# A change to a kernel

A Trainium2 kernel in raw Bass. Each change is traced through the code before it is run; then its result is given, and at the end why.

## The inputs

From the reference program:

~~~python
D_MODEL = 1024
BATCH = 1
SEQ = 128
DEPTH = 2
DEC_BATCH = 1
DEC_SEQ = 512
PAST_LEN = 256
GRID_W = 64
MLA_HEADS = D_MODEL // 128
MLA_NOPE = 64
MLA_ROPE = 32
MLA_V = 64
MLA_Q_RANK = 384
MLA_KV_RANK = 256
ROPE_BASE = 10000.0
Q_BLOCK = 128
HG_HEADS = D_MODEL // 256
HG_DK = 64
HG_DV = 64
HG_CHUNK = 16
HG_Z_CLIP = 60.0
MASK_NEG = -1e30
RW_HEADS = D_MODEL // 256
RW_HD = 64
RW_W_RANK = 64
RW_A_RANK = 64
RW_G_RANK = 128
RW_GN_EPS = 64e-5
N_EXPERTS = 16
EXPERT_FF = 1024
EC_FACTOR = 2
MLA_WIDTH = MLA_HEADS * MLA_V
HG_KW = HG_HEADS * HG_DK
HG_WIDTH = HG_HEADS * HG_DV
RW_WIDTH = RW_HEADS * RW_HD
MIX_WIDTH = MLA_WIDTH + HG_WIDTH + RW_WIDTH
MLA_COLS = MLA_Q_RANK + MLA_KV_RANK + MLA_ROPE
HG_COLS = 3 * HG_KW + 2 * HG_WIDTH
RW_COLS = 3 * RW_WIDTH + 2 * RW_W_RANK + 2 * RW_A_RANK + RW_G_RANK
IN_COLS = MLA_COLS + HG_COLS + RW_COLS
DEEPNORM_ALPHA = (2 * DEPTH) ** 0.25
DEEPNORM_BETA = (8 * DEPTH) ** -0.25
LN_EPS = 1e-5
RMS_EPS = 1e-6
~~~

The reference program's inputs, by name, type and shape:

~~~text
x_prompt: float32 [1, 128, 1024]
x_sample: float32 [1, 512, 1024]
cache_ckv: float32 [1, 2, 256, 256]
cache_krope: float32 [1, 2, 256, 32]
state_hgrn: float32 [1, 2, 2, 4, 64, 64]
state_rwkv: float32 [1, 2, 2, 4, 64, 64]
c: float32 [1, 1024]
c_ctx: float32 [1024]
ada_w: float32 [2, 1024, 6144]
ada_b: float32 [2, 6144]
w_in: float32 [2, 1024, 3104]
mla_q_norm: float32 [2, 384]
mla_w_uq: float32 [2, 384, 768]
mla_kv_norm: float32 [2, 256]
mla_w_ukv: float32 [2, 256, 1024]
hg_lb_logits: float32 [2, 2, 256]
hg_norm: float32 [2, 256]
rw_mu: float32 [2, 2, 1152]
rw_w0: float32 [2, 2, 256]
rw_w2: float32 [2, 2, 64, 256]
rw_a0: float32 [2, 2, 256]
rw_a2: float32 [2, 2, 64, 256]
rw_g2: float32 [2, 128, 256]
rw_k_k: float32 [2, 256]
rw_k_a: float32 [2, 256]
rw_r_k: float32 [2, 256]
rw_gn_w: float32 [2, 256]
rw_gn_b: float32 [2, 256]
w_out: float32 [2, 1024, 1024]
ln_g: float32 [2, 2, 1024]
ln_b: float32 [2, 2, 1024]
router: float32 [2, 1024, 16]
ex_w1: float32 [2, 16, 1024, 1024]
ex_w3: float32 [2, 16, 1024, 1024]
ex_w2: float32 [2, 16, 1024, 1024]
~~~

## The kernel

This version passes the check below. Parts that the changes do not touch are left out, as marked.

~~~python
from contextlib import ExitStack
import numpy as np
import concourse.bass as bass
from concourse import mybir
F32 = mybir.dt.float32
U32 = mybir.dt.uint32
ALU = mybir.AluOpType
ACT = mybir.ActivationFunctionType
AX = mybir.AxisListType.X
P = 128
DEPTH, DM, NPR, NSM = 2, 1024, 128, 512
NTOK = NPR + NSM
# ... lines 13 to 20 left out
HH, HD = 4, 64
HG0 = MLA_COLS
RW0 = HG0 + 5 * HH * HD
NRW = 9
NE, FF = 16, 1024
CAPS, CAPP = 2 * NSM // NE, 2 * NPR // NE
CAP = CAPS + CAPP
WIDE = 96
ORDER = (((0, CAPS, 0, 1), (CAPS, CAP, CAPS, 0)), ((0, CAPS, WIDE - CAPS, 1), (CAPS, CAP, 0, 0)))
C = 64
NCH = NTOK // C
# ... lines 32 to 35 left out
PAD = NTOK + 3
TOKC = MLA_COLS + HH * HD
HGT = 6
WRING = 6
def pad_at(n):
    return n + 1 + (n >= NPR)
# ... lines 42 to 88 left out
PC = {}
# ... lines 90 to 92 left out
    PC[_name] = _n
    _n += _w
NPC = _n
def layout(i):
    f = lambda n: np.asarray(i[n])
    cols = lambda a: a.reshape(DEPTH, -1, P).transpose(0, 2, 1)
# ... lines 99 to 132 left out
class Chain:
    def __init__(self, eng, sem, at=0):
        self.eng, self.sem, self.n = eng, sem, at
    def add(self, ins):
        self.n += 1
        ins.then_inc(self.sem, 1)
        return self.n
    def join(self):
        self.eng.wait_ge(self.sem, self.n)
    def link(self, ins):
        self.add(ins)
        self.join()
def program(nc, d, o, taps=(), depth=DEPTH, stop=99):
    ctx = ExitStack()
    used = []
    with ctx:
# ... lines 149 to 168 left out
        pcol = sb("pcol_sb", [P, NPC])
        prow = sb("prow_sb", [P, 3, 256])
        eps = sb("eps_sb", [P, 3])
        arena = sb("arena", [P, ARENA])
# ... lines 173 to 175 left out
        def part(at, *shape, rows=P, dt=F32):
            n = int(np.prod(shape))
            v = arena[0:rows, at:at + n]
            if dt != F32:
                v = v.bitcast(dt)
            if len(shape) > 1:
                names = "abcdef"[:len(shape)]
                v = v.rearrange(f"p ({' '.join(names)}) -> p {' '.join(names)}", **dict(zip(names, shape)))
            return v, at + n
        hT, a0 = part(0, KD, NTOK)
        mixT = hT
        hgT, a1 = part(a0, HGT, NTOK)
        rwT, a2 = part(a1, NRW, PAD)
# ... lines 189 to 192 left out
        def chain(kind, eng):
            c = Chain(eng, chains[kind], count[kind])
            return c
        def done(kind, c):
            count[kind] = c.n
        S = {n: sem(n) for n in ("ld_const", "tap", "st_y")}
# ... lines 199 to 258 left out
        e.scT, e.lball, e.lb, e.oml, e.modc, e.pcol = scT, lball, lb, oml, modc, pcol
        e.prow, e.eps, e.ps, e.mod_d, e.h2_d, e.part = prow, eps, ps, mod_d, h2_d, part
        e.hT, e.mixT, e.hgT, e.rwT, e.tok, e.gT, e.a0 = hT, mixT, hgT, rwT, tok, gT, a0
        e.a1, e.a2, e.FREE, e.chains, e.count, e.chain = a1, a2, FREE, chains, count, chain
        e.done = done
# ... lines 264 to 299 left out
def phase_modulation(e):
    nc, d, l, S = e.nc, e.d, e.l, e.S
# ... lines 302 to 308 left out
    with nc.Block() as block:
        @block.sync
        def _(sp):
# ... lines 312 to 318 left out
            sp.dma_start(e.pcol[:, :], d["pcol"][l]).then_inc(S["ld_par"], 16)
# ... lines 320 to 357 left out
def phase_project(e):
    nc, d, l, S, ps = e.nc, e.d, e.l, e.S, e.ps
# ... lines 360 to 367 left out
    with nc.Block() as block:
# ... lines 369 to 402 left out
        def place(n):
            kind, a, b = groups[n]
            if kind == "T":
                c0, c1 = (NPR, NTOK) if b else (0, NPR)
                if a < HGT:
                    dst = e.hgT[:, a, c0:c1]
                elif a < HGT + NRW:
                    dst = e.rwT[:, a - HGT, pad_at(c0):pad_at(c0) + c1 - c0]
                else:
                    dst = e.gT[:, a - HGT - NRW, c0:c1]
# ... lines 413 to 417 left out
        def _(act):
            for n in range(0, len(groups), 2):
                act.wait_ge(S["pj_ps"], n + 1)
                kind, a, b = groups[n]
                if kind == "x":
                    g = 1 if a else 0
                    for k in range(4):
                        kk = 4 * b + k
                        i = nc.scalar.activation(e.hT[:, kk, a * P:(a + 1) * P], ps[:, n % 8, k * P:(k + 1) * P], ACT.Identity,
                                                 bias=e.modc[:, g, 0, kk:kk + 1], scale=e.modc[:, g, 1, kk:kk + 1])
                else:
                    dst, src = place(n)
                    i = nc.scalar.activation(dst, src, ACT.Copy)
                i.then_inc(S["pj_act"], 1)
        @block.vector
        def _(dve):
            v = e.chain("dve", dve)
            for col in (0, pad_at(NPR) - 1, PAD - 1):
                v.add(nc.vector.memset(e.rwT[:, :, col:col + 1], 0.0))
# ... lines 437 to 449 left out
            e.done("dve", v)
ATTENTION_SEMS = (
    "st_cache", "ld_mla", "q_norm", "kv_norm", "rms", "tq_ps", "tq_ev", "tk_ps", "tk_ev", "v_ps", "v_ev", "krot_ps",
    "k_rope0", "k_rope", "qk_ps", "qk_free", "sc_ps", "sc_neg", "sc_exp", "pt_ps", "pt_sb", "pv_ps", "pv_o", "mo_ps",
    "mo_ev",
)
def phase_attention(e):
    nc, d, o, l, S, ps, tok = e.nc, e.d, e.o, e.l, e.S, e.ps, e.tok
    NKEY = NTOK + PAST
# ... lines 459 to 462 left out
    cqT, z = e.part(z, 3, NTOK)
# ... lines 464 to 466 left out
    QT, z = e.part(z, 2, NTOK, rows=QK)
    Kh, z = e.part(z, 2, NKEY, rows=QK)
# ... lines 469 to 471 left out
    negm, z = e.part(z, NH * TILES)
    rsum, z = e.part(z, NH * TILES)
    rinv, z = e.part(z, NH * TILES)
    assert z <= ARENA
# ... lines 476 to 481 stand in the diff
    proj = ("q_grid", "rot", "q_ctx", "k_grid", "k_rest")
    with nc.Block() as block:
        @block.sync
        def _(sp):
# ... lines 486 to 494 left out
        def head_product(pe, h, g):
# ... lines 496 to 502 left out
            if kind in ("q_grid", "q_ctx"):
                c0, c1 = (NPR, NTOK) if kind == "q_grid" else (0, NPR)
# ... lines 505 to 507 left out
            elif kind == "rot":
                i = nc.tensor.matmul(ps[NOPE:QK, 7, :], e.rot[NOPE:QK, :], QT[NOPE:QK, b, NPR:NTOK], start=True, stop=True)
            else:
                c0, c1 = (NPR + PAST, NKEY) if kind == "k_grid" else (0, NPR + PAST)
# ... lines 512 to 515 left out
        def keys(t):
            return (0, NPR) if t == 0 else (NPR, NKEY)
        @block.tensor
        def _(pe):
# ... lines 520 to 547 left out
            nc.tensor.matmul(ps[NOPE:QK, 6, :], e.rot[NOPE:QK, :], Kh[NOPE:QK, 0, NPR + PAST:], start=True, stop=True
# ... lines 549 to 553 left out
            def scores(i):
                h, t = units[i]
                if t == 0:
                    pe.wait_ge(S["qk_free"], 5 * (h + 1))
                    pe.wait_ge(S["k_rope"], 1)
# ... lines 559 to 581 left out
            for i, (h, t) in enumerate(units):
# ... lines 583 to 586 left out
                if i == 1:
                    pe.wait_ge(S["k_rope"], 1)
# ... lines 589 to 608 left out
        def _(act):
            a = e.chain("act", act)
# ... lines 611 to 614 left out
            a.add(nc.scalar.activation(st[:, 0:TILES], st[:, 0:TILES], ACT.Sqrt, bias=e.eps[:, 0:1], scale=1.0 / QR))
            nc.scalar.activation(st[:, TILES:], st[:, TILES:], ACT.Sqrt, bias=e.eps[:, 0:1], scale=1.0 / KVR).then_inc(S["rms"], 1)
            for t in range(TILES):
                act.wait_ge(S["tq_ps"], t + 1)
                for k in range(3):
                    m = nc.scalar.activation(cqT[:, k, t * P:(t + 1) * P], ps[:, 2 * (t % 4), k * P:(k + 1) * P], ACT.Copy,
                                             scale=e.pcol[:, PC["qn"] + k:PC["qn"] + k + 1])
                m.then_inc(S["tq_ev"], 1)
            for t in range(KT):
                act.wait_ge(S["v_ps"], t + 1)
                nc.scalar.activation(V[:, t, :], ps[:, t % 4, :], ACT.Copy).then_inc(S["v_ev"], 1)
            def head_evacuate(h, g):
# ... lines 627 to 630 left out
                if kind[0] == "q":
                    c0, c1 = (NPR, NTOK) if kind == "q_grid" else (0, NPR)
                    m = nc.scalar.activation(QT[:, b, c0:c1], ps[0:QK, 7, 0:c1 - c0], ACT.Copy)
                else:
                    c0, c1 = (NPR + PAST, NKEY) if kind == "k_grid" else (0, NPR + PAST)
                    m = nc.scalar.activation(Kh[0:NOPE, b, c0:c1], ps[0:NOPE, 7, 0:c1 - c0], ACT.Copy)
                m.then_inc(S["qk_free"], 1)
            def exponent(i):
# ... lines 639 to 644 left out
                nc.scalar.activation(pr[:, i % 2, 0:c1 - c0], sc[:, 0:c1 - c0], ACT.Exp, bias=negm[:, i:i + 1], scale=SCALE,
# ... lines 646 to 654 left out
            for t in range(TILES):
                act.wait_ge(S["mo_ps"], t + 1)
                nc.scalar.activation(e.mixT[:, 0:4, t * P:(t + 1) * P], ps[:, t % 4, :].rearrange("p (k n) -> p k n", k=4),
                                     ACT.Copy).then_inc(S["mo_ev"], 1)
            e.done("act", a)
        @block.gpsimd
# ... lines 661 to 666 stand in the diff
            dve.wait_ge(S["rms"], 1)
            v.link(nc.vector.reciprocal(st[:, :], st[:, :]))
            for t in range(TILES):
                nc.vector.tensor_scalar(tok[:, t, 0:QR], tok[:, t, 0:QR], st[:, t:t + 1], None, ALU.mult).then_inc(S["q_norm"], 1)
            for t in range(TILES):
                nc.vector.scalar_tensor_tensor(tok[:, t, QR:QR + KVR], tok[:, t, QR:QR + KVR], st[:, TILES + t:TILES + t + 1],
                                               e.prow[:, 0, :], ALU.mult, ALU.mult).then_inc(S["kv_norm"], 1)
            for t in range(KT):
                dve.wait_ge(S["tk_ps"], t + 1)
                at = 0 if t == 0 else (NPR + PAST + (t - 1) * P if t < TILES else NPR + (t - TILES) * P)
# ... lines 677 to 679 left out
            g0 = NPR + PAST
            v.join()
# ... lines 682 to 685 left out
            def rotate(h):
# ... lines 687 to 692 left out
                v.link(nc.vector.tensor_tensor(QT[NOPE:QK, b, NPR:NTOK], QT[NOPE:QK, b, NPR:NTOK], e.rope[NOPE:QK, 0, :], ALU.mult))
                nc.vector.tensor_tensor(QT[NOPE:QK, b, NPR:NTOK], QT[NOPE:QK, b, NPR:NTOK], r1, ALU.add).then_inc(S["qk_free"], 1)
# ... lines 695 to 724 left out
            e.done("dve", v)
HGRN_SEMS = (
    "st_state", "ld_hg", "hg_mask", "hg_zero", "hg_s0", "hg_q", "hg_z", "hg_e", "hg_prep", "hg_kl0", "lv0", "lv1", "at_ps", "at_sb",
    "oh_ps", "ou_sb", "kr_ps", "kr_sb", "kv_ps", "st_new", "hg_state", "hg_g", "hg_o", "hg_sq", "hg_ss", "hg_rt", "hg_on",
)
def phase_hgrn(e):
    nc, d, o, l, S, ps, tok = e.nc, e.d, e.o, e.l, e.S, e.ps, e.tok
# ... lines 732 to 734 left out
    qz = e.mixT[:, 4:8, :].rearrange("p (a b) n -> p a b n", a=2)
    oT = tok[:, :, 0:2 * P].rearrange("p t (a n) -> p t a n", a=2)
    vcol = MLA_COLS
    kT, z = e.part(e.FREE, 4, NTOK)
# ... lines 739 to 745 stand in the diff
        v, z = e.part(z, 2, P); Rb.append(v)
        v, z = e.part(z, 2, P); KRt.append(v)
        v, z = e.part(z, 2, 2, 2, HD); Sst.append(v)
    Sfin, z = e.part(z, 2, 2, HD)
# ... lines 750 to 752 left out
    assert z <= ARENA, z
    sq = kT[:, 0:2, :].rearrange("p a n -> p (a n)").rearrange("p (t a n) -> p t a n", t=TILES, a=2)
    rs = kT[:, 2:4, :]
    og = am[:, 0, 0:2 * NTOK].rearrange("p (a n) -> p a n", a=2)
    units = [(0, 0), (0, 1), (1, 0), (4, 1), (2, 0), (3, 1), (3, 0), (2, 1), (4, 0), (1, 1)]
    U = len(units)
    last = ((4, 0), (1, 1))
    NG = 5
# ... lines 761 to 767 stand in the diff
        c.add(eng.tensor_copy(Pd, f[:, 2 * dr:2 * dr + 2, cols]))
        c.link(eng.memset(Rd, 1.0))
        yield
        near, far = (0, 1) if dr == 0 else (1, 0)
        for j in range(LV):
            h = 1 << j
            n = P // (2 * h)
            for a in range(2):
                c.add(eng.tensor_tensor(
                    QL[dr][:, j, a].rearrange("p b (n h) -> p b n h", h=h),
                    qz[:, a, :, cols].rearrange("p b (n s h) -> p b n s h", s=2, h=h)[:, :, :, far, :],
                    halves(Pd, h, far)[:, a:a + 1].to_broadcast([P, 2, n, h]), ALU.mult))
                yield
            if j:
                c.add(eng.tensor_tensor(halves(KL[dr][:, j - 1], h, near), halves(k, h, near), halves(Rd, h, near), ALU.mult))
                yield
            c.join()
            edge = h - 1 if dr == 0 else 0
            c.link(eng.tensor_tensor(halves(Rd, h, near), halves(Rd, h, near),
                                     halves(Pd, h, far)[:, :, :, edge:edge + 1].to_broadcast([P, 2, n, h]), ALU.mult))
            yield
# ... lines 789 to 800 stand in the diff
    with nc.Block() as block:
        @block.sync
        def _(sp):
            e.clear_last(sp)
            sp.dma_start(hgf, d["hgf"]).then_inc(S["hg_mask"], 16)
            sp.wait_ge(S["hg_s0"], 1)
            for dr in range(2):
                for b in range(2):
                    sp.dma_start(Sst[dr][b * HD:(b + 1) * HD, 1, :, b, :],
# ... lines 810 to 816 left out
        def _(act):
            a = e.chain("act", act)
            for i, (c0, c1) in enumerate(parts):
                act.wait_ge(S["hg_z"], i + 1)
                a.add(nc.scalar.activation(kT[:, :, c0:c1], f[:, :, c0:c1], ACT.Sigmoid, scale=-1.0))
                a.join()
# ... lines 823 to 828 left out
                a.join()
                nc.scalar.activation(q[:, :, c0:c1], q[:, :, c0:c1], ACT.Silu).then_inc(S["hg_q"], 1)
            for u, (t, dr) in enumerate(units):
                if (t, dr) in last:
                    continue
                act.wait_ge(S["kr_ps"], u + 1)
                if u >= 2:
                    act.wait_ge(S["kv_ps"], u - 1)
                nc.scalar.activation(KRt[dr], ps[:, 7, 0:2 * P].rearrange("p (a b) -> p a b", a=2), ACT.Copy
# ... lines 838 to 841 left out
            for p in range(2):
                act.wait_ge(S["hg_ss"], p + 1)
                nc.scalar.activation(rs[:, p, :], ps[:, 2 * p:2 * p + 2, :].rearrange("p a b -> p (a b)")[:, 0:NTOK], ACT.Sqrt,
                                     bias=e.eps[:, 0:1], scale=1.0 / HD).then_inc(S["hg_rt"], 1)
            e.done("act", a)
        @block.gpsimd
        def _(pool):
            c = e.chain("pool", pool)
# ... lines 850 to 852 left out
            c.join()
            k = 0
            for u, (t, dr) in enumerate(units):
                if dr == 0:
                    continue
                if k < 2:
                    pool.wait_ge(S["hg_prep"], k + 1)
# ... lines 860 to 866 stand in the diff
                pool.wait_ge(S["lv1"], k)
            e.done("pool", c)
        @block.tensor
        def _(pe):
            def scores(u):
                t, dr = units[u]
                cols = slice(t * P, (t + 1) * P)
                def level(hp, j, dst):
                    nc_k = kT[:, 2 * dr + hp, cols] if j == 1 else KL[dr][:, j - 2, hp, :]
                    return nc.tensor.matmul(dst, nc_k, QL[dr][:, j - 1, hp].rearrange("p b n -> p (b n)"), start=True, stop=True)
                pe.wait_ge(S[f"lv{dr}"], u // 2 + 1)
                for g in range(NG):
                    if u:
                        pe.wait_ge(S["at_sb"], NG * (u - 1) + g + 1)
                    if g < 4:
                        two = ps[:, g, :].rearrange("p (b n) -> p b n", b=2)
                        if g % 2 == 0:
                            nc.tensor.matmul(two[:, :, 0:P], kT[:, 2 * dr + g // 2, cols], qz[:, g // 2, :, cols], start=True, stop=True)
# ... lines 885 to 889 left out
                    else:
                        for hp in range(2):
                            m = level(hp, LV, ps[:, g, hp * P:(hp + 1) * P])
                    m.then_inc(S["at_ps"], 1)
            def out(u):
# ... lines 895 to 898 left out
                if t:
                    if k == 1:
                        pe.wait_ge(S["ld_hg"], 64)
                    else:
                        pe.wait_ge(S["st_new"], u - 1)
# ... lines 904 to 910 stand in the diff
                        r = slice(b * HD, (b + 1) * HD)
                        h = 2 * hp + b
                        vals = tok[:, t, vcol + h * HD:vcol + (h + 1) * HD]
                        at = 2 * hp * 512 + b * 256
                        nc.tensor.matmul(whole[r], vals, am[:, u % 2, at:at + P], start=t == 0, stop=False)
                        for j in range(1, LV + 1):
                            hf = 1 << (j - 1)
                            at = (2 * hp * 512 + b * 256 + P + (j - 1) * HP if j <= 2 else
                                  (2 * hp + 1) * 512 + b * 256 + (j - 3) * HP if j < LV else 4 * 512 + h * HP)
                            m = nc.tensor.matmul(whole[r].rearrange("p (n s h) -> p n s h", s=2, h=hf)[:, :, 1 - dr, :], vals,
                                                 am[:, u % 2, at:at + HP], start=False, stop=j == LV)
                m.then_inc(S["oh_ps"], 1)
            for u, (t, dr) in enumerate(units):
                scores(u)
                if (t, dr) not in last:
# ... lines 926 to 929 left out
                    m.then_inc(S["kr_ps"], 1)
                if u:
                    out(u - 1)
                if (t, dr) not in last:
                    pe.wait_ge(S["kr_sb"], u + 1)
                    for hh in range(HH):
# ... lines 936 to 946 left out
        def _(dve):
            v = e.chain("dve", dve)
            for c0, c1 in parts:
                nc.vector.tensor_scalar(f[:, :, c0:c1], f[:, :, c0:c1], 60.0, -60.0, ALU.min, ALU.max).then_inc(S["hg_z"], 1)
                if c0 == 0:
                    for dr in range(2):
                        v.add(nc.vector.memset(Sst[dr], 0.0))
                    v.join()
                    dve.sem_inc(S["hg_s0"], 1)
            def prepare(i):
# ... lines 957 to 960 left out
                    v.add(nc.vector.tensor_scalar(kT[:, c, c0:c1], kT[:, c, c0:c1], e.oml[:, c:c + 1], None, ALU.mult))
                v.join()
                dve.sem_inc(S["hg_prep"], 1)
            def run_levels(u):
                if u < 4:
# ... lines 966 to 972 stand in the diff
            def collect(u):
                t, dr = units[u]
                dve.wait_ge(S["oh_ps"], u + 1)
                src = ps[:, 5 + u % 2, 0:2 * P].rearrange("p (a n) -> p a n", a=2)
# ... lines 977 to 981 left out
            def state(u):
# ... lines 983 to 987 left out
                if t == 0:
                    v.link(nc.vector.tensor_copy(Sfin[:, dr], src))
                    dve.sem_inc(S["hg_state"], 1)
                else:
                    dve.wait_ge(S["ld_hg"], 64)
                    for a in range(2):
                        for b in range(2):
                            r = slice(b * HD, (b + 1) * HD)
                            v.add(nc.vector.scalar_tensor_tensor(Sst[dr][r, (k + 1) % 2, a, b], Sst[dr][r, k % 2, a, b],
                                                                 Ft[r, u, a:a + 1], src[r, a], ALU.mult, ALU.add))
                    v.join()
                dve.sem_inc(S["st_new"], 1)
# ... lines 1000 to 1005 left out
            for u, (t, dr) in enumerate(units):
                for g in range(NG):
                    dve.wait_ge(S["at_ps"], NG * u + g + 1)
                    if g == 0 and u >= 2:
                        dve.wait_ge(S["oh_ps"], u - 1)
# ... lines 1011 to 1029 left out
            dve.sem_inc(S["hg_o"], 1)
            dve.wait_ge(S["hg_g"], 1)
            tiled = lambda a: a.rearrange("p (t n) -> p t n", t=TILES)
            for p in range(2):
                v.add(nc.vector.scalar_tensor_tensor(tiled(og[:, p, :]), tiled(e.gT[:, p, :]), e.pcol[:, PC["hn"] + p:PC["hn"] + p + 1],
                                                     oT[:, :, p, :], ALU.mult, ALU.mult))
            for p in range(2):
                dve.wait_ge(S["hg_rt"], p + 1)
                v.link(nc.vector.reciprocal(rs[:, p, :], rs[:, p, :]))
# ... lines 1039 to 1045 stand in the diff
    "ro_ev", "dxy_ps", "ls", "m_sb", "mt_ps", "mt_sb", "xy", "xy1",
)
def phase_rwkv(e):
    nc, d, o, l, S, ps = e.nc, e.d, e.o, e.l, e.S, e.ps
    R = slice(0, NTOK)
    HI, LO = slice(C, P), slice(0, C)
# ... lines 1052 to 1060 stand in the diff
    KBt, z = e.part(z, 2, 4, P)
    RH, z = e.part(z, HH, HD)
    Sm, z = e.part(z, 4, 2, HD)
    Sn, z = e.part(z, 4, 2, HD)
    S0, z = e.part(z, 4, HD)
# ... lines 1066 to 1068 left out
    Yst, z = e.part(z, 2, TILES, HH, P)
    sq, _ = e.part(yst0, NCH * HH * HD, rows=C)
    Ms, z1 = e.part(e.a0, 2, HH, P)
    Mj, z1 = e.part(z1, 2, 2, HH, P)
    assert z1 <= e.a1
# ... lines 1074 to 1087 stand in the diff
    g2, z = e.part(z, HH * HD)
    assert z <= ARENA, z
    cut = ((NPR, NTOK), (0, NPR))
    DECAY = -float(np.exp(-0.5))
    steps = [(0, 1), (1, 0)] + [(2 + i, NCH - 1 - i) for i in range(NCH - 2)]
    NS = len(steps)
    LVC = 5
    def blockrow(c):
        return slice(C * (c % 2), C * (c % 2) + C)
    first = (True, False) + (True,) * 4 + (False,) * 4
    pc = e.pcol
    def col(name, i):
        return pc[:, PC[name] + i:PC[name] + i + 1]
    def ck(c):
        return slice(C * c, C * c + C)
    def by_chunk(a):
        return a.rearrange("p (c t) -> p c t", t=C)
    lora = [(w, dr, pair, i) for w in range(2) for dr in range(2) for pair in range(2) for i in range(2)]
    with nc.Block() as block:
        @block.sync
        def _(sp):
            e.clear_last(sp)
            sp.dma_start(wwa, d["w_wa"][l]).then_inc(S["ld_rw"], 16)
            sp.dma_start(g2, d["w_g2"][l]).then_inc(S["ld_rw"], 16)
            sp.dma_start(S0, d["s_rw"][l].rearrange("d a p v -> p (d a) v")).then_inc(S["ld_rw"], 16)
            sp.wait_ge(S["rw_fin"], 1)
            for dr in range(2):
                for par in range(2):
                    sp.dma_start(o["n_rw"][0, l, dr].rearrange("(a b) v k -> b v a k", a=2)[par],
                                 So[par * HD:(par + 1) * HD, 2 * dr:2 * dr + 2, par * HD:(par + 1) * HD]).then_inc(S["st_rw"], 16)
            sp.wait_ge(S["st_rw"], 64)
# ... lines 1119 to 1131 stand in the diff
                nc.scalar.activation(T[:, p, R], kk[:, p, R], ACT.Square).then_inc(S["rw_ksq"], 1)
            for n, (w, dr, pair, i) in enumerate(lora):
                act.wait_ge(S["lo_ps"], n + 1)
                c0, c1 = cut[i]
                dst = by_chunk(AR[:, 2 * dr + pair, 0, c0:c1]) if w == 0 else KB[:, 2 * dr + pair, c0 // C:c1 // C, 1, :]
                nc.scalar.activation(dst, by_chunk(ps[:, n % 4 * 2 + dr, 0:c1 - c0]), ACT.Sigmoid, bias=col("a0" if w else "w0", 2 * dr + pair)
                                     ).then_inc(S["lo_ev"], 1)
            a.add(nc.scalar.activation(F[:, 8, R], F[:, 8, R], ACT.Sigmoid))
            for n in range(NCH // 2):
                act.wait_ge(S["vt_ps"], n + 1)
                nc.scalar.activation(Vc[:, 2 * n:2 * n + 2, :], ps[LO, 2 * (n % 2), :].rearrange("p (a b) -> p a b", a=2), ACT.Copy
                                     ).then_inc(S["vt_ev"], 1)
# ... lines 1144 to 1146 left out
            for dp in range(4):
                act.wait_ge(S["rw_E"], dp + 1)
                nc.scalar.activation(T[:, 2, R], T[:, 0, R], ACT.Exp, scale=-1.0).then_inc(S["rw_ex"], 1)
# ... lines 1150 to 1154 left out
            for t in range(TILES):
                for ln in range(2):
# ... lines 1157 to 1159 left out
                    nc.scalar.activation(Ms[:, ln], ps[:, 6 + ln, :].rearrange("p (a b) -> p a b", a=HH), ACT.Copy
                                         ).then_inc(S["mt_sb"], 1)
                for j in range(LVC):
                    for ln in range(2):
                        act.wait_ge(S["t1_ps"], (LVC * t + j) * 2 + ln + 1)
                        nc.scalar.activation(T1[:, ln], ps[:, 4 + ln, :].rearrange("p (a b) -> p a b", a=HH), ACT.Copy
                                             ).then_inc(S["t1_sb"], 1)
            for s in range(-1, NS):
                if s >= 0:
                    for dr in range(2):
                        act.wait_ge(S["u_ps"], 2 * s + dr + 1)
                        nc.scalar.activation(VU[HI, s % 2, 4 * dr:4 * dr + 4], ps[HI, 5 + dr, 0:4 * HD].rearrange("p (a b) -> p a b", a=4),
                                             ACT.Copy, scale=-1.0).then_inc(S["u_sb"], 1)
                if s + 1 < NS:
                    act.wait_ge(S["kb_ps"], s + 2)
                    nc.scalar.activation(KBt[:, (s + 1) % 2], ps[:, 4, :].rearrange("p (a b) -> p a b", a=4), ACT.Copy
                                         ).then_inc(S["kb_sb"], 1)
            act.wait_ge(S["fin_ps"], 1)
            nc.scalar.activation(So.rearrange("p a b -> p (a b)"), ps[:, 6, :], ACT.Copy).then_inc(S["rw_fin"], 1)
            act.wait_ge(S["gn_c"], 1)
            nc.scalar.activation(sq, ys.rearrange("p a b -> p (a b)"), ACT.Square).then_inc(S["gn_sq"], 1)
            act.wait_ge(S["gn_var"], 1)
            nc.scalar.activation(rs, rs, ACT.Sqrt, bias=e.eps[LO, 2:3], scale=1.0 / HD).then_inc(S["gn_rt"], 1)
            for k in range(2):
                act.wait_ge(S["ro_ps"], k + 1)
                nc.scalar.activation(e.mixT[:, 6 + k, :], ps[:, 2 * k:2 * k + 2, :].rearrange("p a b -> p (a b)")[:, 0:NTOK],
                                     ACT.Copy).then_inc(S["ro_ev"], 1)
            e.done("act", a)
        @block.gpsimd
        def _(pool):
            c = e.chain("pool", pool)
            for dp in range(4):
                dr, p = divmod(dp, 2)
                if dp == 0:
                    pool.wait_ge(S["lo_ev"], len(lora))
                    pool.wait_ge(S["rw_kn"], 2)
                c.link(nc.gpsimd.tensor_scalar(by_chunk(T[:, 1, R]), KB[:, dp, :, 1, :], -1.0, col("ka", p), ALU.add, ALU.mult))
                c.link(nc.gpsimd.tensor_scalar(T[:, 1, R], T[:, 1, R], 1.0, None, ALU.add))
                c.link(nc.gpsimd.tensor_tensor(KB[:, dp, :, 0, :], by_chunk(T[:, 1, R]), by_chunk(F[:, 2 + p, R]), ALU.mult))
                if dr == 0:
                    c.link(nc.gpsimd.tensor_copy(by_chunk(F[:, 6 + p, R]), KB[:, dp, :, 0, :]))
                else:
                    c.link(nc.gpsimd.tensor_tensor(by_chunk(F[:, 6 + p, R]), by_chunk(F[:, 6 + p, R]), KB[:, dp, :, 0, :], ALU.add))
                nc.gpsimd.tensor_tensor(KB[:, dp, :, 1, :], KB[:, dp, :, 1, :], by_chunk(kk[:, p, R]), ALU.mult).then_inc(S["rw_kd"], 1)
                pool.wait_ge(S["rw_kd"], dp + 1)
            for p in range(2):
                c.link(nc.gpsimd.tensor_tensor(F[:, 6 + p, R], F[:, 6 + p, R], F[:, p, R], ALU.mult))
                nc.gpsimd.tensor_scalar(F[:, 6 + p, R], F[:, 6 + p, R], col("rk", p), None, ALU.mult).then_inc(S["rw_bon"], 1)
# ... lines 1208 to 1217 left out
            for t in range(TILES):
                for ln in range(2):
# ... lines 1220 to 1224 left out
                    pool.sem_inc(S["xy1"], 1)
# ... lines 1226 to 1229 left out
            pool.wait_ge(S["vt_ev"], NCH // 2)
# ... lines 1231 to 1240 left out
        def _(pe):
            pe.wait_ge(S["ld_rw"], 48)
            pe.wait_ge(S["rw_th"], 1)
            for n, (w, dr, pair, i) in enumerate(lora):
                if n >= 4:
                    pe.wait_ge(S["lo_ev"], n - 3)
                c0, c1 = cut[i]
                r = slice(C * dr, C * dr + C)
                nc.tensor.matmul(ps[:, n % 4 * 2 + dr, 0:c1 - c0], wwa[r, w, pair * P:(pair + 1) * P], F[r, 6 + w, c0:c1],
                                 start=True, stop=True).then_inc(S["lo_ps"], 1)
            pe.wait_ge(S["lo_ev"], len(lora))
            for n in range(NCH // 2):
                if n >= 2:
                    pe.wait_ge(S["vt_ev"], n - 1)
# ... lines 1255 to 1258 left out
                m.then_inc(S["vt_ps"], 1)
            for p in range(2):
                pe.wait_ge(S["rw_ksq"], p + 1)
                for i, (c0, c1) in enumerate(cut):
                    m = nc.tensor.matmul(ps[:, 4 + 2 * p + i, 0:c1 - c0], e.blk[:, :], T[:, p, c0:c1], start=True, stop=True)
                    m.then_inc(S["kn_ps"], 1)
# ... lines 1265 to 1304 left out
            def matrices(s):
# ... lines 1306 to 1309 left out
                for par in range(2):
                    for dp in range(4):
                        r, c = slice(HD * par, HD * par + HD), chunks[dp // 2]
                        m = nc.tensor.matmul(ps[:, par, dp * P:(dp + 1) * P], KB[r, dp, c].rearrange("p a b -> p (a b)"),
                                             AR[r, dp, :, ck(c)], start=True, stop=True)
                    m.then_inc(S["m_ps"], 1)
                for dp in range(4):
                    m = nc.tensor.transpose(ps[:, 4, dp * P:(dp + 1) * P], KB[:, dp, chunks[dp // 2]].rearrange("p a b -> p (a b)"),
                                            e.ident[:, :])
                m.then_inc(S["kb_ps"], 1)
            def with_state(dst, dp, c, w, s):
                nc.tensor.matmul(dst, AR[:, dp, w, ck(c)], Sm[:, dp].rearrange("p a b -> p (a b)"), start=True, stop=False,
                                 skip_group_check=True)
                for par in range(2):
                    u = 2 * dp + par
                    m = nc.tensor.matmul(dst[:, par * HD:(par + 1) * HD], M[:, s % 2, u, w * C:(w + 1) * C], VU[:, s % 2, u, :],
# ... lines 1326 to 1328 left out
            for s, chunks in enumerate(steps):
# ... lines 1330 to 1339 left out
                for dr in range(2):
                    c = chunks[dr]
                    for h in range(HH):
# ... lines 1343 to 1362 left out
            for c in range(NCH):
                for p in range(2):
                    m = nc.tensor.matmul(ps[LO, 7, c * HH + 2 * p:c * HH + 2 * p + 2], F[:, 6 + p, ck(c)], e.blk[:, 0:P:C],
                                         start=True, stop=True)
            m.then_inc(S["bo_ps"], 1)
            for c in range(NCH):
                m = nc.tensor.matmul(ps[LO, c // 2, (c % 2) * 256:(c % 2 + 1) * 256], F[:, 8, ck(c)], g2, start=True, stop=True)
            m.then_inc(S["ga_ps"], 1)
            pe.wait_ge(S["rw_out"], 1)
            for k in range(2):
                for c in range(NCH):
                    m = nc.tensor.transpose(ps[:, 2 * k + c // 8, (c % 8) * C:(c % 8 + 1) * C], ys[:, c, k * P:(k + 1) * P],
                                            e.ident[LO, LO])
                m.then_inc(S["ro_ps"], 1)
# ... lines 1377 to 1400 stand in the diff
                dve.wait_ge(S["kn_ps"], 2 * p + 2)
                for i, (c0, c1) in enumerate(cut):
                    m = nc.vector.tensor_scalar(T[:, p, c0:c1], ps[:, 4 + 2 * p + i, 0:c1 - c0], 1e-12, None, ALU.max)
                    if i == 0:
                        v.link(m)
                m.then_inc(S["rw_kmax"], 1)
            for p in range(2):
                dve.wait_ge(S["rw_krt"], p + 1)
                v.link(nc.vector.reciprocal(T[:, p, R], T[:, p, R]))
                dve.wait_ge(S["rw_k0"], p + 1)
                nc.vector.tensor_tensor(kk[:, p, R], kk[:, p, R], T[:, p, R], ALU.mult).then_inc(S["rw_kn"], 1)
            dve.wait_ge(S["rw_kn"], 2)
            dve.wait_ge(S["lo_ev"], len(lora))
            for dp in range(4):
# ... lines 1415 to 1423 left out
                m0, e0 = (C // 2 - 1, C - 1) if dr == 0 else (C // 2, 0)
# ... lines 1425 to 1428 left out
                v.link(nc.vector.tensor_tensor(g, g, per(mid).to_broadcast([P, NCH, C]), ALU.subtract))
# ... lines 1430 to 1433 left out
                for w in range(2):
                    v.add(nc.vector.tensor_tensor(KB[:, dp, :, w, :], KB[:, dp, :, w, :], by_chunk(T[:, 2, R]), ALU.mult))
                dve.wait_ge(S["rw_ex"], 3 * dp + 2)
                v.add(nc.vector.tensor_tensor(AR[:, dp, 1, R], AR[:, dp, 1, R], F[:, p, R], ALU.mult))
# ... lines 1438 to 1440 left out
                dve.sem_inc(S["rw_pre"], 1)
            v.link(nc.vector.tensor_tensor(G, end, mid, ALU.subtract))
            for dst, src, rows in ((slice(0, 1), slice(1, 2), (0, 2)), (slice(2, NCH - 1), slice(3, NCH), (0, 2)),
                                   (slice(1, 2), slice(0, 1), (2, 4)), (slice(3, NCH), slice(2, NCH - 1), (2, 4))):
                q = slice(*rows)
                v.link(nc.vector.tensor_tensor(G[:, q, dst], G[:, q, dst], mid[:, q, src], ALU.add))
            dve.sem_inc(S["rw_G0"], 1)
# ... lines 1448 to 1451 left out
            dve.wait_ge(S["ld_rw"], 48)
            for par, r in enumerate((LO, HI)):
                v.add(nc.vector.tensor_copy(Gb[r, :, :, par:par + 1], G[r].rearrange("p a (c o) -> p a c o", o=1)))
                for dr, c in ((0, 2), (1, NCH - 1)):
                    v.add(nc.vector.tensor_tensor(S0b[r, 2 * dr:2 * dr + 2, par, :], S0[r, 2 * dr:2 * dr + 2, :],
                                                  mid[r, 2 * dr:2 * dr + 2, c:c + 1].to_broadcast([C, 2, HD]), ALU.mult))
            v.join()
            dve.sem_inc(S["sm"], 1)
            dve.wait_ge(S["rw_bon"], 2)
            for t in range(TILES):
                for ln in range(2):
# ... lines 1463 to 1468 left out
                    v.join()
                    dve.sem_inc(S["ls"], 1)
                for j in range(LVC):
                    for ln in range(2):
                        dve.wait_ge(S["dxy_ps"], (LVC * t + j) * 2 + ln + 1)
                        if j < LVC - 1:
                            v.add(nc.vector.tensor_tensor(X[:, ln], X[:, ln], ps[:, 2 * ln, :].rearrange("p (a b) -> p a b", a=HH),
# ... lines 1476 to 1478 left out
                        dve.sem_inc(S["xy"], 1)
# ... lines 1480 to 1487 left out
            for s, chunks in enumerate(steps):
# ... lines 1489 to 1501 left out
                if s == 1:
                    v.link(nc.vector.tensor_copy(Sm, S0b))
                    dve.sem_inc(S["rw_sfin"], 1)
                dve.sem_inc(S["sm"], 1)
# ... lines 1506 to 1513 left out
                dve.sem_inc(S["y_ev"], 1)
# ... lines 1515 to 1520 left out
            dve.sem_inc(S["gn_c"], 1)
            dve.wait_ge(S["gn_sq"], 1)
            v.link(nc.vector.reduce_sum(rs, sq.rearrange("p (n v) -> p n v", v=HD), AX))
            dve.sem_inc(S["gn_var"], 1)
# ... lines 1525 to 1537 left out
            dve.sem_inc(S["rw_out"], 1)
            e.done("dve", v)
def norm_steps(e, pre, src, brow, gb, y, st, src_ready, src_sem):
    nc, S, x = e.nc, e.S, e.x
    def vector(dve, v):
        dve.wait_ge(S[pre + "ld"], 32)
        for t in range(TILES):
# ... lines 1545 to 1553 left out
            if src_sem:
                dve.sem_inc(S[src_sem], 1)
# ... lines 1556 to 1560 left out
            dve.sem_inc(S[pre + "var"], 1)
# ... lines 1562 to 1564 left out
            dve.sem_inc(S[pre + "nm"], 1)
# ... lines 1566 to 1578 left out
    def loads(sp, which):
# ... lines 1580 to 1586 left out
        sp.sem_inc(S[pre + "ld"], 32)
# ... lines 1588 to 1592 left out
    nc, d, l, S, ps = e.nc, e.d, e.l, e.S, e.ps
# ... lines 1594 to 1682 left out
def phase_route(e):
    nc, d, l, S, ps = e.nc, e.d, e.l, e.S, e.ps
# ... lines 1685 to 1697 left out
    with nc.Block() as block:
# ... lines 1699 to 1744 left out
        def _(dve):
# ... lines 1746 to 1760 left out
            dve.sem_inc(S["lg_c"], 1)
# ... lines 1762 to 1765 left out
            dve.sem_inc(S["aff"], 1)
# ... lines 1767 to 1776 left out
            dve.sem_inc(S["top"], 1)
# ... lines 1778 to 1793 left out
def phase_experts(e):
    nc, d, l, S, ps = e.nc, e.d, e.l, e.S, e.ps
# ... lines 1796 to 1800 left out
    rows = (hA[:, :, 0:CAP], hB)
    blocks = [(t, h) for t in range(1, TILES) for h in range(2)] + [(0, 0), (0, 1)]
    with nc.Block() as block:
# ... lines 1804 to 1818 left out
        def _(pool):
            with pool.Fori(0, NI) as i:
                for b in range(2):
                    pool.wait_ge(S["xe_used"], i * 2 + (b + 1))
                    pool.sem_inc(S["turn"], 1)
                    nc.gpsimd.tensor_copy(ic[:, b:b + 1], iu[:, bass.ds(i * 2 + b, 1)]).then_inc(S["ic"], 1)
                    pool.wait_ge(S["ic"], i * 2 + (b + 1))
                    pool.sem_inc(S["turn"], 1)
# ... lines 1827 to 1888 left out
        def _(act):
            with act.Fori(0, NI) as i:
                for b in range(2):
# ... lines 1892 to 1901 left out
                    nc.scalar.activation(yC[b * 32:b * 32 + CAPP, :], yes[c0:c0 + CAPP, :], ACT.Copy).then_inc(S["yc_sb"], 1)
                    nc.scalar.activation(yP[p0:p0 + CAPS, :], yes[p0:p0 + CAPS, :], ACT.Copy).then_inc(S["ye_sb"], 1)
        @block.vector
        def _(dve):
# ... lines 1906 to 1910 left out
            for name, n in (("ye_sb", 2), ("g_sb", 1), ("sc_ev", 2), ("he", 2), ("xe_used", 2)):
                dve.sem_inc(S[name], n)
            def tokens(b, at):
# ... lines 1914 to 1921 left out
                dve.sem_inc(S["xe_used"], 1)
# ... lines 1923 to 1927 left out
                dve.sem_inc(S["xt_sb"], 1)
            def add(i):
                for k, (t, h) in enumerate(blocks):
                    dve.wait_ge(S["sp_ps"], i * 10 + (k + 1))
                    nc.vector.tensor_tensor(yacc[:, t, h * 512:(h + 1) * 512], yacc[:, t, h * 512:(h + 1) * 512], ps[:, 6 + h, :],
                                            ALU.add).then_inc(S["sc_ev"], 1)
# ... lines 1934 to 1957 left out
    nc, S = e.nc, e.S
# ... lines 1959 to 2003 left out
~~~

## The check

Each version is built for the chip and then run in the instruction-level simulator with its race detector on. The run must end, and the outputs must be finite and agree with the reference within bounds. A version can fail by a data race, a semaphore race, a deadlock, NaN or inf, wrong values, a read of memory that it has not written, or a refusal by the build. The simulator fills memory that was never written with NaN and refuses most reads of bytes that still belong to an earlier tile. The race detector takes semaphore waits and drains, with what follows from them, as order. Queue order serves between TensorE's matmuls and transposes, except in the row-tile case below; on another engine it does not order a compute instruction's write after an earlier compute instruction's read, whatever the distance. It also counts as data races, when nothing orders them, two engines on one PSUM bank and 32-partition quadrant, reads included; two matmuls from different row tiles of one tiling mode into one bank and quadrant; and two Pool instructions in which different Q7 cores both read or both write the same 16 partitions, the cores being counted from each operand's start partition. A wait on an engine's compute instruction covers its earlier compute instructions. Most reads of SBUF or PSUM bytes last written under another tensor's name are refused, padding included.

## Change 1, to the kernel above

~~~diff
--- before.py
+++ after.py
@@ -476,6 +476,7 @@
     rt = pT[NOPE:QK].rearrange("p a b -> p (a b)")
     units = [(h, t) for h in range(NH) for t in range(TILES)]
     U = len(units)
+    om, z = e.part(z, NRW)
     r1, z = e.part(z, NSM)
     assert z <= ARENA, z
     r1 = r1[NOPE:QK]
@@ -661,6 +662,21 @@
         def _(pool):
             pool.wait_ge(S["k_rope0"], 1)
             nc.gpsimd.tensor_copy(Kh[NOPE:QK, 1, :], Kh[NOPE:QK, 0, :]).then_inc(S["k_rope"], 1)
+            pool.wait_ge(S["k_rope"], 1)
+            c = e.chain("pool", pool)
+            mu = [e.pcol[:, PC[n]:PC[n] + NRW] for n in ("mu0", "mu1")]
+            c.link(nc.gpsimd.tensor_tensor(om, mu[0], mu[1], ALU.add))
+            c.link(nc.gpsimd.tensor_scalar(om, om, -1.0, 1.0, ALU.mult, ALU.add))
+            for n in range(NRW):
+                for by, scale in ((0, om), (-1, mu[0]), (1, mu[1])):
+                    for c0, c1 in ((0, NPR), (NPR, NTOK)):
+                        q0 = pad_at(c0) + by
+                        c.add(nc.gpsimd.tensor_scalar(e.mixT[:, 5 + by, c0:c1], e.rwT[:, n, q0:q0 + c1 - c0], scale[:, n:n + 1], None,
+                                                      ALU.mult))
+                c.join()
+                c.link(nc.gpsimd.tensor_tensor(e.mixT[:, 5, :], e.mixT[:, 5, :], e.mixT[:, 4, :], ALU.add))
+                c.link(nc.gpsimd.tensor_tensor(e.rwT[:, n, 0:NTOK], e.mixT[:, 5, :], e.mixT[:, 6, :], ALU.add))
+            e.done("pool", c)
         @block.vector
         def _(dve):
             v = e.chain("dve", dve)
@@ -739,7 +755,7 @@
     QL, QF, KL, KR, Pb, Rb, KRt, Sst = [], [], [], [], [], [], [], []
     for _ in range(2):
         v, z = e.part(z, LV, 2, 2, HP); QL.append(v)
-        v, z = e.part(z, 2, P); QF.append(v)
+        v, z = e.part(z, 2, 2, P); QF.append(v)
         v, z = e.part(z, LV - 1, 2, P); KL.append(v)
         v, z = e.part(z, 2, P); KR.append(v)
         v, z = e.part(z, 2, P); Pb.append(v)
@@ -761,7 +777,10 @@
     parts = ((0, P), (P, NTOK))
     def halves(a, h, s):
         return a.rearrange("p a (n s h) -> p a n s h", s=2, h=h)[:, :, :, s, :]
-    def levels(eng, c, u, tile_free):
+    def levels(eng, c, u):
+        def read():
+            if u >= 4:
+                eng.wait_ge(S["oh_ps"], u - 3)
         t, dr = units[u]
         cols = slice(t * P, (t + 1) * P)
         Pd, Rd, k = Pb[dr], Rb[dr], kT[:, 2 * dr:2 * dr + 2, cols]
@@ -789,12 +808,12 @@
             c.link(eng.tensor_tensor(halves(Pd, h, far), halves(Pd, h, far),
                                      halves(Pd, h, near)[:, :, :, edge:edge + 1].to_broadcast([P, 2, n, h]), ALU.mult))
             yield
-        tile_free()
         end = P - 1 if dr == 0 else 0
         c.add(eng.tensor_copy(Ft[:, u, :], Pd[:, :, end:end + 1].rearrange("p a b -> p (a b)")))
         c.add(eng.tensor_tensor(KR[dr], k, Rd, ALU.mult))
         yield
-        c.link(eng.tensor_tensor(QF[dr], q[:, :, cols], Pd, ALU.mult))
+        read()
+        c.link(eng.tensor_tensor(QF[dr][:, u // 2 % 2], q[:, :, cols], Pd, ALU.mult))
     def bank(g):
         w = 512 if g < 4 else 256
         return ps[:, g, 0:w], slice(512 * g, 512 * g + w)
@@ -860,7 +879,7 @@
                     pool.wait_ge(S["hg_q"], k + 1)
                 if k:
                     pool.wait_ge(S["at_ps"], NG * (u - 1))
-                for _ in levels(nc.gpsimd, c, u, lambda: pool.wait_ge(S["oh_ps"], u - 1) if k else None):
+                for _ in levels(nc.gpsimd, c, u):
                     pass
                 k += 1
                 nc.gpsimd.memset(Rb[1][:, 0, 0:1], 1.0).then_inc(S["lv1"], 1)
@@ -904,7 +923,7 @@
                 for hp in range(2):
                     whole = ps[:, 5 + u % 2, hp * P:(hp + 1) * P]
                     if t:
-                        nc.tensor.matmul(whole, Sst[dr][:, k % 2, hp].rearrange("p b v -> p (b v)"), QF[dr][:, hp, :],
+                        nc.tensor.matmul(whole, Sst[dr][:, k % 2, hp].rearrange("p b v -> p (b v)"), QF[dr][:, k % 2, hp, :],
                                          start=True, stop=False)
                     pe.wait_ge(S["at_sb"], NG * (u + 1))
                     for b in range(2):
@@ -966,7 +985,7 @@
                     dve.wait_ge(S["hg_q"], u // 2 + 1)
                 if u == 0:
                     dve.wait_ge(S["hg_kl0"], 1)
-                for _ in levels(nc.vector, v, u, lambda: dve.wait_ge(S["oh_ps"], u - 1) if u else None):
+                for _ in levels(nc.vector, v, u):
                     yield
                 nc.vector.memset(Rb[0][:, 0, 0:1], 1.0).then_inc(S["lv0"], 1)
                 dve.wait_ge(S["lv0"], u // 2 + 1)
@@ -1039,7 +1058,7 @@
                 nc.vector.tensor_tensor(e.mixT[:, 4 + p, :], og[:, p, :], rs[:, p, :], ALU.mult).then_inc(S["hg_on"], 1)
             e.done("dve", v)
 RWKV_SEMS = (
-    "ld_rw", "rw_om", "rw_f0", "rw_feat", "rw_th", "rw_k0", "rw_ksq", "lo_ps", "lo_ev", "vt_ps", "vt_ev", "kn_ps",
+    "ld_rw", "rw_th", "rw_k0", "rw_ksq", "lo_ps", "lo_ev", "vt_ps", "vt_ev", "kn_ps",
     "rw_kmax", "rw_krt", "rw_kn", "rw_kd", "rw_bon", "rw_E", "rw_ex", "rw_pre", "rw_G0", "rw_G", "m_ps", "l_ps",
     "kb_ps", "kb_sb", "mj", "t1_ps", "t1_sb", "sm", "vz", "rh_ps", "rh_sb", "u_ps", "u_sb", "rs_ps", "y_ps", "y_ev",
     "rw_sfin", "fin_ps", "rw_fin", "st_rw", "gn_c", "gn_sq", "gn_var", "gn_rt", "bo_ps", "ga_ps", "rw_out", "ro_ps",
@@ -1052,9 +1071,8 @@
     kk, z = e.part(e.a0, 2, NTOK)
     T, z = e.part(z, 3, NTOK)
     assert z <= e.a1
-    KB, z = e.part(e.a1, 4, NCH, 2, C)
-    assert z <= e.a2
-    F, z = e.part(e.a2, NRW, NTOK)
+    F = e.rwT[:, :, 0:NTOK]
+    KB, z = e.part(e.a2, 4, NCH, 2, C)
     AR, z = e.part(z, 4, 2, NTOK)
     Vc, z = e.part(z, NCH, HH * HD, rows=C)
     VU, z = e.part(z, 2, 8, HD)
@@ -1074,14 +1092,14 @@
     M, z1 = e.part(e.a0, 2, 8, P)
     So, z1 = e.part(z1, 4, P)
     assert z1 <= e.a1
-    X, z1 = e.part(e.a2, 2, HH, P)
+    X, z1 = e.part(e.a1, 2, HH, P)
     T1, z1 = e.part(z1, 2, HH, P)
-    ys, _ = e.part(e.a2, NCH, HH * HD, rows=C)
+    ys, z1 = e.part(e.a1, NCH, HH * HD, rows=C)
+    assert z1 <= e.a1 + 4 * PAD
     mid, z = e.part(z, 4, NCH)
     end, z = e.part(z, 4, NCH)
     G, z = e.part(z, 4, NCH)
     Gb, z = e.part(z, 4, NCH, 2)
-    om, z = e.part(z, NRW)
     mu, z = e.part(z, NCH * HH, rows=C)
     rs, z = e.part(z, NCH * HH, rows=C)
     wwa, z = e.part(z, 2, HH * HD)
@@ -1119,13 +1137,6 @@
         @block.scalar
         def _(act):
             a = e.chain("act", act)
-            act.wait_ge(S["rw_om"], 1)
-            for c in range(NRW):
-                for c0, c1 in cut:
-                    q0 = pad_at(c0)
-                    nc.scalar.activation(F[:, c, c0:c1], e.rwT[:, c, q0:q0 + c1 - c0], ACT.Copy, scale=om[:, c:c + 1]
-                                         ).then_inc(S["rw_f0"], 1)
-            act.wait_ge(S["rw_feat"], 1)
             nc.scalar.activation(F[:, 6, R], F[:, 6, R], ACT.Tanh).then_inc(S["rw_th"], 1)
             for p in range(2):
                 act.wait_ge(S["rw_k0"], p + 1)
@@ -1377,24 +1388,6 @@
         @block.vector
         def _(dve):
             v = e.chain("dve", dve)
-            mu0, mu1 = (pc[:, PC[n]:PC[n] + NRW] for n in ("mu0", "mu1"))
-            v.link(nc.vector.tensor_tensor(om, mu0, mu1, ALU.add))
-            nc.vector.tensor_scalar(om, om, -1.0, 1.0, ALU.mult, ALU.add).then_inc(S["rw_om"], 1)
-            for c in range(NRW):
-                dve.wait_ge(S["rw_f0"], 2 * (c + 1))
-                for c0, c1 in cut:
-                    q0 = pad_at(c0) - 1
-                    v.add(nc.vector.scalar_tensor_tensor(F[:, c, c0:c1], e.rwT[:, c, q0:q0 + c1 - c0], col("mu0", c), F[:, c, c0:c1],
-                                                         ALU.mult, ALU.add))
-            v.join()
-            for c in range(NRW):
-                for c0, c1 in cut:
-                    q0 = pad_at(c0) + 1
-                    v.add(nc.vector.scalar_tensor_tensor(F[:, c, c0:c1], e.rwT[:, c, q0:q0 + c1 - c0], col("mu1", c), F[:, c, c0:c1],
-                                                         ALU.mult, ALU.add))
-            v.join()
-            dve.sem_inc(S["rw_feat"], 1)
-            dve.wait_ge(S["rw_feat"], 1)
             for p in range(2):
                 nc.vector.tensor_scalar(kk[:, p, R], F[:, 2 + p, R], col("kk", p), None, ALU.mult).then_inc(S["rw_k0"], 1)
             for p in range(2):
~~~

### Trace

1. Hunks in the diff's order.
 - Attention: `om` (9 floats) is carved before `r1`.
 - Attention Pool: after `k_rope` it builds `om`, and for each of 9 rows writes `mixT[:, 4..6]` and overwrites `rwT[:, n, 0:NTOK]`, on the "pool" chain.
 - HGRN: `QF` becomes `[2, 2, P]` per direction.
 - `levels`: loses `tile_free` and gains `read()`, which waits `oh_ps >= u-3` for `u >= 4`.
 - `levels` tail: the wait moves from before the `Ft` and `KR` writes to just before the `QF` write, whose slot is `u // 2 % 2`.
 - Pool and DVE callers of `levels`: the lambdas go.
 - PE `out`: reads `QF[dr][:, k % 2, hp, :]`.
 - `RWKV_SEMS`: loses `rw_om`, `rw_f0`, `rw_feat`.
 - RWKV: `F` becomes a view of `rwT`, and `KB` moves to `e.a2`.
 - RWKV: `X`, `T1`, `ys` move to `e.a1`, and `om` goes.
 - RWKV Activation and DVE: the feature loops and their waits go.

2. Attention space and operands. Growth is 9 floats (36 bytes) per partition, and the total cannot be formed from the printed lines. `tensor_scalar` with a `[P, 1]` scalar and `None`, and `tensor_tensor`, are on SBUF operands only; the Trainium skill bars GpSimd from PSUM. `pcol` is loaded in an earlier block.

3. Is the token shift indexed correctly? `pad_at(0) = 1`, `pad_at(128) = 130`, PAD = 643. Zero columns are 0, 129 and 642. For `by = -1`, `q0` is 0 and 129, and the second run covers 129..640. For `by = 1`, `q0` is 2 and 131, covering 2..129 and 131..642. Slots are 5, 4, 6 for 0, -1, 1. The sum is `om*x + mu0*prev + mu1*next`, as the removed code had it.

4. Can the in-place store to `rwT` overtake its reads? In each row, six `c.add` are followed by `c.join()`. Two `c.link` follow, so the store starts after all six have completed, and row n+1 starts after that store. Counts: 2 + 9*(6+2) = 74, recorded by `e.done("pool", c)`. Pool's earlier copy starts at partition 64, so its cores are numbered differently. `pool.wait_ge(S["k_rope"], 1)` puts its completion before the new work, which satisfies the skill's point that consecutive Pool instructions are not a barrier between cores.

5. Does anything else in attention use `mixT[:, 4:7]`? The printed final evacuation writes `mixT[:, 0:4]` only. The start of the attention layout is left out. HGRN afterwards uses rows 4:8 as `qz`, in a later block.

6. `QF` reuse. Same-direction units are u, u+2, u+4, so the slot at u was last used by u-4. `out(u-4)` raises `oh_ps` to u-3. For u = 5 the wait is 2, which covers `out(0)` and `out(1)`; for u = 9 it is 6, which covers `out(5)`. For u = 0..3 both slots of both directions are fresh. The alternation matches `k % 2` if k is `u // 2`, whose line is left out. `QF` closes.

7. What else did `tile_free()` protect? Old order: wait `oh_ps >= u-1`, then write `Ft`, then `KR`, then `QF`. `Ft[:, u, :]` is separate per unit, so it needs nothing. `KR[dr]` is one buffer per direction, still `part(z, 2, P)`, and it is rewritten at unit u after serving unit u-2. Its write, `c.add(eng.tensor_tensor(KR[dr], k, Rd, ALU.mult))`, now stands before `read()`.

8. Who reads `KR`? `scores` reads `kT`, `KL`, `QL` and `qz`; `out` reads `Sst`, `QF`, `tok` and `am`. PE also has the group ending `m.then_inc(S["kr_ps"], 1)`, whose bank 7 result Activation copies to `KRt`. The instruction lines of that group are left out, but its result name and place fix it as the transpose of `KR[dr]`. Per unit, PE issues `scores(u)`, then that group, then `out(u-1)`. So under the old wait, `oh_ps >= u-1` meant `out(u-2)` had finished, issued in trip u-1 after the group of u-2. That covered the read.

9. Does another wait cover it on Pool? The printed Pool loop has `hg_prep` (k < 2), `hg_q`, `at_ps >= NG*(u-1)`, its own chain and `lv1`. First repeat, u = 3: `at_ps >= 10`. That count is reached by the last increment of `scores(1)`. The group reading `KR[1]` for unit 1 is issued after that increment, so the wait does not cover it. Covering it would take an 11th increment, from `scores(2)`. For u = 3 `read()` waits nothing at all.

10. Could `hg_prep` or `hg_q` imply it? They report early gate preparation and Silu per part, both ahead of unit 1's reads. The lines that issue `hg_q` precede Activation's first `kr_ps` wait. Pool's own earlier waits at u = 1 say less. So at u = 3, Pool's write of `KR[1]` and PE's read of `KR[1]` for unit 1 have no path between them.

11. Middle and last trips. At u = 5, `at_ps >= 20` covers `scores(3)` but not the group of unit 3. `read()` comes after the write and asks only `oh_ps >= 2`, below the needed 4. At u = 7, `at_ps >= 30` leaves the group of unit 5 uncovered. At u = 9 `at_ps >= 40` does the same for unit 7. The gap repeats on every Pool trip after the first. DVE's direction 0 has the same reordering, but the scheduling of its generator is left out, so nothing is claimed there.

12. RWKV layout. `KB` is 4*10*2*64 = 5120 floats where `F` had 5760, so the later tiles up to `Gb` fall by 640. `X` and `T1` take 2048 floats and `ys` 2560, under 4*643 = 2572, so row 4 of `F` is untouched; the same rows 0..3 were overlaid before. `F` rows now step 643, which the printed slices and `by_chunk` accept.

13. Removed waits in RWKV. `F` is finished two blocks earlier, so Tanh, `kk` and PE's read of row 7 need no `rw_feat`. No printed line still names the three dropped semaphores.

14. Weighing. The shift, `QF` and the RWKV overlay close. The `KR[1]` rewrite is unordered with the transposes of the unit two back, whatever the actual timing, because no wait connects them. A race detector that works from waits should report it at u = 3 in the first layer. Values might even come out right, since PE's transposes are short beside Pool's level loop. The forecast is a data race in SBUF.

Verdict before the run: it fails with a data race (chance of passing: 8 in 100).

### Result

The version failed with a data race.

~~~text
RaceCondition: Single-core race (core 0)
WRITE(arena) without proper synchronization with prior op READ(arena) which is PE instruction #1199, but this WRITE is only synchronized with PE instructions through #1198.
Prior Instruction I-3670 :  PE Matmult wait:S[st_new]>=1 out=[dt.float32@ps_set+3584:[[4096, 128], [1, 128]]] in=[dt.float32@ident_sb_set:[[128, 128], [1, 128]], dt.float32@arena_set+32443:[[40600, 128], [1, 128]]] start_tensor_calc=True stop_tensor_calc=True is_transpose=True tile_size=(128, 128) tile_position=(0, 0) 
Current Instruction I-3418 :  PL TensorTensor out=[dt.float32@arena_set+32443:[[40600, 128], [1, 256]]] in=[dt.float32@arena_set+22459:[[40600, 128], [640, 2], [1, 128]], dt.float32@arena_set+32955:[[40600, 128], [1, 256]]] op=AluOpType.mult  update:S[pool_chain]++1
~~~

## Trying a fix

Steps 7 to 9 found this fault. I-3418 is Pool's KR[1] write at arena+32443, unit 3; I-3670 is unit 1's transpose into bank 7, PE #1199. Pool's `at_ps` wait reaches only #1198. A `kr_ps` wait before the KR write supplies the order on both engines.

~~~diff
--- before.py
+++ after.py
@@ -811,4 +811,6 @@
         end = P - 1 if dr == 0 else 0
         c.add(eng.tensor_copy(Ft[:, u, :], Pd[:, :, end:end + 1].rearrange("p a b -> p (a b)")))
+        if u >= 2:
+            eng.wait_ge(S["kr_ps"], u - 1)
         c.add(eng.tensor_tensor(KR[dr], k, Rd, ALU.mult))
         yield
~~~

`kr_ps` rises once for each of units 0 to 7, so `u - 1` names the group of unit u-2, and u = 9 asks 8, which is reached. The old `oh_ps` wait asked for a later PE event at nearly the same place, so no new deadlock should arise. `QF` keeps its two slots and its later wait. The remaining risk is a fault in the RWKV overlays or the moved token shift, which the run had not yet fully shown. Chance of passing: 80 in 100.

The patched version passed the check.

The run confirms that waiting for `kr_ps` before the `KR` write closes the race, and no second fault showed; the patched version was not run on a chip. The patch cures the fault and keeps `QF` doubled and the late `read()`. That unit 3 met unit 1 fits `st_new>=1` but rests partly on left-out lines. The shared line puts the same wait on DVE's direction too. Whether that direction had the fault turns on left-out lines, and no run tested it alone.

## Why change 1 failed

The rule is the check's: a write needs waits that order it after another engine's read. Before the change, `tile_free()` stood ahead of the `Ft` and `KR` writes and gave that order through `oh_ps >= u-1`.

A chip would be exposed too: the Trainium skill's architecture page calls unsynced concurrent access to one memory a real hazard. Whether values would actually spoil there is not run.

The trace in hindsight. The forecast was right, by the real cause. Step 9 decided it, with `at_ps >= 10` ending at `scores(1)`, just before the transposes.

Step 11 is false in one number: "asks only `oh_ps >= 2`, below the needed 4". For u = 5 the value 3 is enough, because `out(2)` is issued in trip 3 after unit 3's transposes; 4 was the old wait's value. The gap stands, as 2 is below 3.

Step 8 inferred the transposes from left-out lines, and the message confirms them. Step 6 took k as `u // 2` from a left-out line. The patched version settles the token shift, `QF` and RWKV layout doubts for the simulator only.

To carry over. When a wait is moved later or narrowed because one buffer it guarded was doubled, list every other reused buffer written after its old place. For each, find a wait that covers that buffer's last reader on the other engine.
